# Output projection stage: block-major MIX scratch layout, and the post-norm, residual add and output stores spread over the next token group

A Trainium2 kernel in raw Bass for eight cores, reviewed for correctness before it was run.

## The reference

~~~python
import math
import jax, jax.numpy as jnp
from jax import lax
import numpy as np
D_MODEL = 4096
BATCH = 4
SEQ = 4096
DEPTH = 1
CHUNK = 64
N_META = 16
Q_BLOCK = 128
NEG_INF = -1e30
RMS_EPS = 1e-6
MIX_WIDTH = D_MODEL
DIFF_WIDTH = MIX_WIDTH // 2
MLA_WIDTH = MIX_WIDTH - DIFF_WIDTH
DIFF_HEAD_DIM = 128
DIFF_V_DIM = 2 * DIFF_HEAD_DIM
DIFF_HEADS = DIFF_WIDTH // DIFF_V_DIM
DIFF_QK_WIDTH = DIFF_HEADS * 2 * DIFF_HEAD_DIM
MLA_NOPE = 128
MLA_ROPE = 64
MLA_V_DIM = 128
MLA_HEADS = MLA_WIDTH // MLA_V_DIM
Q_LORA = 1536
KV_LORA = 512
ROPE_THETA = 10000.0
IN_SIZES = (DIFF_QK_WIDTH, DIFF_QK_WIDTH, DIFF_WIDTH, DIFF_WIDTH,
            Q_LORA, KV_LORA, MLA_ROPE, MLA_WIDTH)
IN_WIDTH = sum(IN_SIZES)
kernel_name = 'hybrid_diffattn_mla_meta_chunk_causal'
def _rms_norm(x, g):
    xf = x.astype(jnp.float32)
    y = xf * lax.rsqrt(jnp.mean(xf * xf, axis=-1, keepdims=True) + RMS_EPS)
    return (y * g.astype(jnp.float32)).astype(x.dtype)
def _rope(x, cos, sin):
    half = x.shape[-1] // 2
    x1, x2 = x[..., :half], x[..., half:]
    c = cos.astype(x.dtype)
    s = sin.astype(x.dtype)
    return jnp.concatenate([x1 * c - x2 * s, x1 * s + x2 * c], axis=-1)
def _alibi_slopes(n_heads):
    return 2.0 ** (-8.0 * jnp.arange(1, n_heads + 1, dtype=jnp.float32) / n_heads)
def _chunk_id(pos):
    return jnp.where(pos < N_META, 0, (pos - N_META) // CHUNK + 1)
def _chunk_causal_mask(q_pos, k_pos):
    return _chunk_id(k_pos)[None, :] <= _chunk_id(q_pos)[:, None]
def _sweep(attend, q_arrays, pos):
    meta_out = attend(tuple(q[:, :N_META] for q in q_arrays), pos[:N_META], N_META)
    total = pos.shape[0]
    n_blk = (total - N_META) // Q_BLOCK
    def to_blocks(q):
        r = q[:, N_META:]
        r = r.reshape((r.shape[0], n_blk, Q_BLOCK) + r.shape[2:])
        return jnp.moveaxis(r, 1, 0)
    blocks = tuple(to_blocks(q) for q in q_arrays)
    pos_blocks = pos[N_META:].reshape(n_blk, Q_BLOCK)
    out = lax.map(lambda xs: attend(xs[:-1], xs[-1], total), blocks + (pos_blocks,))
    out = jnp.moveaxis(out, 0, 1)
    out = out.reshape((out.shape[0], n_blk * Q_BLOCK) + out.shape[3:])
    return jnp.concatenate([meta_out, out], axis=1)
def _diff_attention(q, k, v, lam, pos, slopes):
    scale = DIFF_HEAD_DIM ** -0.5
    def attend(qb, q_pos, n_keys):
        (qb,) = qb
        kb = k[:, :n_keys]
        vb = v[:, :n_keys]
        k_pos = pos[:n_keys]
        dist = jnp.abs(q_pos[:, None] - k_pos[None, :]).astype(jnp.float32)
        bias = -slopes[:, None, None] * dist[None]
        s = jnp.einsum('bqhmd,bkhmd->bmhqk', qb, kb,
                       preferred_element_type=jnp.float32) * scale + bias
        s = jnp.where(_chunk_causal_mask(q_pos, k_pos), s, NEG_INF)
        p = jax.nn.softmax(s, axis=-1)
        w = p[:, 0] - lam * p[:, 1]
        return jnp.einsum('bhqk,bkhe->bqhe', w.astype(vb.dtype), vb)
    return _sweep(attend, (q,), pos)
def _mla_attention(q_nope, q_rope, k_nope, k_rope, v, pos):
    scale = (MLA_NOPE + MLA_ROPE) ** -0.5
    def attend(qb, q_pos, n_keys):
        qn, qr = qb
        k_pos = pos[:n_keys]
        s = (jnp.einsum('bqhd,bkhd->bhqk', qn, k_nope[:, :n_keys], preferred_element_type=jnp.float32)
             + jnp.einsum('bqhr,bkr->bhqk', qr, k_rope[:, :n_keys], preferred_element_type=jnp.float32)) * scale
        s = jnp.where(_chunk_causal_mask(q_pos, k_pos), s, NEG_INF)
        p = jax.nn.softmax(s, axis=-1)
        vb = v[:, :n_keys]
        return jnp.einsum('bhqk,bkhe->bqhe', p.astype(vb.dtype), vb)
    return _sweep(attend, (q_nope, q_rope), pos)
def _hybrid_layer(h, pos, cos, sin, slopes, lambda_init, norm_pre, w_in,
                  lq1, lk1, lq2, lk2, subln, g_cq, g_ckv, w_uq, w_ukv, w_out, norm_post):
    b, l, _ = h.shape
    u = _rms_norm(h, norm_pre)
    z = jnp.einsum('bld,de->ble', u, w_in)
    points = []
    acc = 0
    for size in IN_SIZES[:-1]:
        acc += size
        points.append(acc)
    dq, dk, dv, dg, cq, ckv, kr, mg = jnp.split(z, points, axis=-1)
    dq = dq.reshape(b, l, DIFF_HEADS, 2, DIFF_HEAD_DIM)
    dk = dk.reshape(b, l, DIFF_HEADS, 2, DIFF_HEAD_DIM)
    dv = dv.reshape(b, l, DIFF_HEADS, DIFF_V_DIM)
    f32 = jnp.float32
    lam = (jnp.exp(jnp.sum(lq1.astype(f32) * lk1.astype(f32)))
           - jnp.exp(jnp.sum(lq2.astype(f32) * lk2.astype(f32))) + lambda_init)
    oa = _diff_attention(dq, dk, dv, lam, pos, slopes)
    oa = _rms_norm(oa, subln) * (1.0 - lambda_init)
    out_a = oa.reshape(b, l, DIFF_WIDTH) * jax.nn.silu(dg)
    cq = _rms_norm(cq, g_cq)
    q = jnp.einsum('blr,re->ble', cq, w_uq).reshape(b, l, MLA_HEADS, MLA_NOPE + MLA_ROPE)
    q_nope, q_rope = q[..., :MLA_NOPE], q[..., MLA_NOPE:]
    q_rope = _rope(q_rope, cos[:, None, :], sin[:, None, :])
    ckv = _rms_norm(ckv, g_ckv)
    kv = jnp.einsum('blr,re->ble', ckv, w_ukv).reshape(b, l, MLA_HEADS, MLA_NOPE + MLA_V_DIM)
    k_nope, v = kv[..., :MLA_NOPE], kv[..., MLA_NOPE:]
    k_rope = _rope(kr, cos, sin)
    ob = _mla_attention(q_nope, q_rope, k_nope, k_rope, v, pos)
    out_b = ob.reshape(b, l, MLA_WIDTH) * jax.nn.silu(mg)
    mix = jnp.concatenate([out_a, out_b], axis=-1)
    y = jnp.einsum('ble,ed->bld', mix, w_out)
    return h + _rms_norm(y, norm_post)
def setup_inputs(seed: int = 0) -> dict:
    key = jax.random.key(seed)
    ks = jax.random.split(key, 16)
    f32 = jnp.float32
    nrm = lambda k, shape, s: jax.random.normal(k, shape, f32) * s
    gain = lambda k, shape: 1.0 + 0.02 * jax.random.normal(k, shape, f32)
    return {
        'x': nrm(ks[0], (BATCH, SEQ, D_MODEL), 1.0),
        'meta_tokens': nrm(ks[1], (N_META, D_MODEL), 1.0),
        'norm_pre': gain(ks[2], (DEPTH, D_MODEL)),
        'w_in': nrm(ks[3], (DEPTH, D_MODEL, IN_WIDTH), D_MODEL ** -0.5),
        'diff_lambda_q1': nrm(ks[4], (DEPTH, DIFF_HEAD_DIM), 0.1),
        'diff_lambda_k1': nrm(ks[5], (DEPTH, DIFF_HEAD_DIM), 0.1),
        'diff_lambda_q2': nrm(ks[6], (DEPTH, DIFF_HEAD_DIM), 0.1),
        'diff_lambda_k2': nrm(ks[7], (DEPTH, DIFF_HEAD_DIM), 0.1),
        'diff_subln': gain(ks[8], (DEPTH, DIFF_V_DIM)),
        'mla_norm_q': gain(ks[9], (DEPTH, Q_LORA)),
        'mla_norm_kv': gain(ks[10], (DEPTH, KV_LORA)),
        'w_uq': nrm(ks[11], (DEPTH, Q_LORA, MLA_HEADS * (MLA_NOPE + MLA_ROPE)), Q_LORA ** -0.5),
        'w_ukv': nrm(ks[12], (DEPTH, KV_LORA, MLA_HEADS * (MLA_NOPE + MLA_V_DIM)), KV_LORA ** -0.5),
        'w_out': nrm(ks[13], (DEPTH, MIX_WIDTH, D_MODEL), MIX_WIDTH ** -0.5),
        'norm_post': gain(ks[14], (DEPTH, D_MODEL)),
    }
def reference(x, meta_tokens, norm_pre, w_in, diff_lambda_q1, diff_lambda_k1, diff_lambda_q2,
              diff_lambda_k2, diff_subln, mla_norm_q, mla_norm_kv, w_uq, w_ukv, w_out, norm_post):
    b = x.shape[0]
    meta = jnp.broadcast_to(meta_tokens[None].astype(x.dtype), (b, N_META, x.shape[-1]))
    h = jnp.concatenate([meta, x], axis=1)
    total = h.shape[1]
    pos = jnp.arange(total, dtype=jnp.int32)
    inv_freq = 1.0 / (ROPE_THETA ** (jnp.arange(0, MLA_ROPE, 2, dtype=jnp.float32) / MLA_ROPE))
    ang = pos.astype(jnp.float32)[:, None] * inv_freq[None, :]
    cos, sin = jnp.cos(ang), jnp.sin(ang)
    slopes = _alibi_slopes(DIFF_HEADS)
    for layer in range(DEPTH):
        lambda_init = 0.8 - 0.6 * math.exp(-0.3 * layer)
        h = _hybrid_layer(h, pos, cos, sin, slopes, lambda_init, norm_pre[layer], w_in[layer],
                          diff_lambda_q1[layer], diff_lambda_k1[layer], diff_lambda_q2[layer],
                          diff_lambda_k2[layer], diff_subln[layer], mla_norm_q[layer],
                          mla_norm_kv[layer], w_uq[layer], w_ukv[layer], w_out[layer], norm_post[layer])
    return h[:, N_META:]
~~~

## The kernel before

This version passed the check below.

Parts that the change does not touch are left out, as marked.

~~~python
from contextlib import ExitStack
import numpy as np
import concourse.bass as bass
import concourse.mybir as mybir
from concourse.bass_utils import run_bass_kernel_spmd
F32 = mybir.dt.float32
BF16 = mybir.dt.bfloat16
AF = mybir.ActivationFunctionType
ALU = mybir.AluOpType
AX = mybir.AxisListType
ENGS = ['pe', 'act', 'dve', 'pool', 'sp']
SEM_CAP = 12000
DEBUG = False
class T:
    __slots__ = ('name', 'w', 'r')
    def __init__(self, name=''):
        self.name = name
        self.w = None
        self.r = []
class Op:
    __slots__ = ('eng', 'fn', 'raw', 'oth', 'dma', 'key', 'sig', 'sem', 'val', 'name')
class Prog:
# ... lines 23 to 90 left out
    def emit(self, stack):
# ... lines 92 to 100 left out
        def newsem(tag):
            nsem[0] += 1
            return stack.enter_context(nc.semaphore(f"s{nsem[0]}_{tag}"))
# ... lines 104 to 124 left out
        self.nsem = nsem[0]
        handles = {'pe': 'tensor', 'act': 'scalar', 'dve': 'vector', 'pool': 'gpsimd', 'sp': 'sync'}
        with nc.Block() as block:
            for e in ENGS:
                ops = self.ops[e]
                def body(eng, ops=ops):
                    waited = {}
                    for op in ops:
                        w = {}
                        for d in need[id(op)]:
                            k = d.sem.num
                            if k not in w or w[k][1] < d.val:
# ... lines 137 to 144 left out
                        if op.dma:
                            if not isinstance(ins, (list, tuple)):
                                ins = [ins]
                            assert len(ins) == op.dma, (op.name, len(ins), op.dma)
                            for i in ins:
                                i.then_inc(op.sem, 16)
# ... lines 151 to 154 left out
class Arena:
# ... lines 156 to 161 left out
    def alloc(self, free_shape, dtype, name=''):
# ... lines 163 to 170 left out
        a = a[:, 0:n]
        if len(free_shape) == 2:
            a = a.rearrange("p (a b) -> p a b", a=free_shape[0])
        elif len(free_shape) == 3:
            a = a.rearrange("p (a b c) -> p a b c", a=free_shape[0], b=free_shape[1])
        return a
# ... lines 177 to 179 left out
    def at(self, lo, free_shape, dtype):
# ... lines 181 to 185 left out
        for a, b, o in self.recs:
            if a < lo + nbytes and lo < b:
                t.r += [r for r in list(o.r) + [o.w] if r is not None and r not in t.r]
        self.recs.append((lo, lo + nbytes, t))
        self.place[id(t)] = (lo, (nbytes + 63) // 64 * 64)
        return ap, t
    def flat(self, t, dtype):
        lo, n = self.place[id(t)]
        return self.base[:, lo // 4:(lo + n) // 4].bitcast(dtype)
    def fit(self, holes, free_shape, dtype):
# ... lines 196 to 207 left out
class Rot:
# ... lines 209 to 211 left out
    def next(self):
        it = self.items[self.i % len(self.items)]
        self.i += 1
        return it
D = 4096
KC = 32
NTOK = 4112
NOWN = 2048
INW = 12352
C_DQ, C_DK, C_DV, C_DG, C_CQ, C_CKV, C_KR, C_MG = 0, 2048, 4096, 6144, 8192, 9728, 10240, 10304
EPS = 1e-6
NEG = -30000.0
ARENA_BYTES = 207 * 1024
SLAB_COLS = [c0 + 256 * i for c0, n in ((C_DQ, 8), (C_DK, 8), (C_DV, 8), (C_DG, 8), (C_CQ, 6), (C_CKV, 2), (C_MG, 8)) for i in range(n)]
SLAB_OF = {c0: i for i, c0 in enumerate(SLAB_COLS)}
def _blocks(par):
    return [8 * j + 2 * i + o for j in range(4) for o in (1 - par, par) for i in range(4)]
def build_nc():
    nc = bass.Bass("TRN2", target_bir_lowering=False)
    dk = "ExternalOutput" if DEBUG else "Internal"
    def din(name, shape, dt=F32):
        return nc.dram_tensor(name, list(shape), dt, kind="ExternalInput").ap()
    def dscr(name, shape, dt):
        return nc.dram_tensor(name, list(shape), dt, kind=dk).ap()
    xT = din("xT", [8, 128, 32, 512])
    xTm = din("xTm", [128, 32, 16])
    xo = din("xo", [NOWN, D])
    w_in = din("w_in", [48, 128, 8192])
    w_kr = din("w_kr", [128, 4096])
    w_uq = din("w_uq", [128, 36864])
    w_ukv = din("w_ukv", [128, 16384])
    w_out = din("w_out", [8, 128, 16384])
    gpre_d = din("gpre", [128, 32])
    gcq_d = din("gcq", [128, 12])
    gckv_d = din("gckv", [128, 4])
    gsub_d = din("gsub", [1, 256])
    gpost_d = din("gpost", [1, D])
    lam4_d = din("lam4", [4, 128])
    ident_d = din("ident", [128, 128])
    cosk_d = din("cosk", [128, NTOK])
    sink_d = din("sink", [128, NTOK])
    cosq_d = din("cosq", [128, NOWN])
    sinq_d = din("sinq", [128, NOWN])
    abias_d = din("abias", [128, 8 * 33 * 9])
    b2d_d = din("b2d", [128, 18 * 128])
    out_d = nc.dram_tensor("out", [NOWN, D], F32, kind="ExternalOutput").ap()
    QD = dscr("QD", [16, 128, NOWN], BF16)
    KD = dscr("KD", [16, 128, NTOK], BF16)
    VD = dscr("VD", [NTOK, 2048], BF16)
    GD = dscr("GD", [NOWN, 2048], F32)
    QN = dscr("QN", [16, 128, NOWN], BF16)
    QR = dscr("QR", [8, 128, NOWN], BF16)
    KN = dscr("KN", [16, 128, NTOK], BF16)
    KR = dscr("KR", [128, NTOK], BF16)
    VM = dscr("VM", [NTOK, 2048], BF16)
    GM = dscr("GM", [NOWN, 2048], F32)
    MIX = dscr("MIX", [32, 128, NOWN], BF16)
    CK = dscr("CK", [4, 128, NTOK], BF16)
    CQ = dscr("CQ", [12, 128, NOWN], BF16)
    UT = dscr("UT", [4, 128, 32, 512], BF16)
    RP = dscr("RP", [4, 512], F32)
    WOB = nc.dram_tensor("WOB", [16, 128, 8192], BF16, kind="Internal").ap()
    stack = ExitStack()
    with stack:
        arena_t = stack.enter_context(nc.sbuf_tensor("arena", [128, ARENA_BYTES // 4], F32))
        ps_t = stack.enter_context(nc.psum_tensor("ps", [128, 4096], F32))
        P = Prog(nc)
        bank = [ps_t[:, i * 512:(i + 1) * 512] for i in range(8)]
        Tb = [T(f"bank{i}") for i in range(8)]
        dram_T = {}
        def DT(*key):
            t = dram_T.get(key)
            if t is None:
                t = T(str(key))
                dram_T[key] = t
            return t
        A = Arena(arena_t[:], ARENA_BYTES)
        identf = A.alloc([128], F32)
        identb = A.alloc([128], BF16)
        onesb = A.alloc([128], BF16)
        onesf = A.alloc([128], F32)
        gpre = A.alloc([32], F32)
        gcq = A.alloc([12], F32)
        gckv = A.alloc([4], F32)
        gsubB = A.alloc([256], F32)
        lams = A.alloc([8], F32)
        epsc = A.alloc([1], F32)
        Tc = T("consts")
        Tlam = T("lam")
        const_base = A.off
        P.add('sp', lambda e: [e.dma_start(out=dst, in_=src) for dst, src in ((gpre, gpre_d), (identf, ident_d), (gcq, gcq_d), (gckv, gckv_d), (gsubB, gsub_d.partition_broadcast(128)))],
              writes=[Tc], dma=5, key='c')
        P.add('dve', lambda e: e.tensor_copy(out=identb, in_=identf), reads=[Tc], writes=[Tc])
        P.add('dve', lambda e: e.memset(onesb, 1.0), writes=[Tc])
        P.add('dve', lambda e: e.memset(onesf, 1.0), writes=[Tc])
# ... lines 307 to 309 left out
        holes = stage_a(nc, P, A, bank, Tb, DT, dict(
            xT=xT, xTm=xTm, w_in=w_in, w_kr=w_kr, w_uq=w_uq, w_ukv=w_ukv, KD=KD, VD=VD, GD=GD, QD=QD, QN=QN, QR=QR, KN=KN, KR=KR, VM=VM, GM=GM,
            CK=CK, CQ=CQ, UT=UT, RP=RP, epsc=epsc, onesb=onesb, onesf=onesf, identf=identf, gpre=gpre, gcq=gcq, gckv=gckv, gsubB=gsubB, Tc=Tc,
            lams=lams, Tlam=Tlam, lam4_d=lam4_d, cosk_d=cosk_d, sink_d=sink_d, cosq_d=cosq_d, sinq_d=sinq_d))
        cC = stage_c(nc, P, A, bank, Tb, DT, dict(MIX=MIX, xo=xo, gpost_d=gpost_d, out_d=out_d, WOB=WOB))
        left, keep = stage_b(nc, P, A, bank, Tb, DT, holes, cC, dict(ps=ps_t[:],
            identb=identb, onesb=onesb, Tc=Tc, neglam=neglam, Tlam=Tlam,
            abias_d=abias_d, b2d_d=b2d_d,
            QD=QD, KD=KD, VD=VD, GD=GD, QN=QN, QR=QR, KN=KN, KR=KR, VM=VM, GM=GM, MIX=MIX, w_out=w_out, WOB=WOB))
        cC['main'](const_base, left, keep)
        P.barrier()
        P.emit(stack)
        print("semaphores used:", P.nsem, "ops:", {e: len(P.ops[e]) for e in ENGS})
    return nc
def stage_a(nc, P, A, bank, Tb, DT, c):
    xT, xTm, w_in, w_kr, w_uq, w_ukv = c['xT'], c['xTm'], c['w_in'], c['w_kr'], c['w_uq'], c['w_ukv']
    KD, VD, GD, QD, QN, QR, KN, KR, VM, GM = (c[k] for k in ['KD', 'VD', 'GD', 'QD', 'QN', 'QR', 'KN', 'KR', 'VM', 'GM'])
    CK, CQ, UT, RP = c['CK'], c['CQ'], c['UT'], c['RP']
# ... lines 328 to 349 left out
    SSB = 7
    sqb = [None]
    def lam_of():
# ... lines 353 to 356 left out
        lw4 = lamw.rearrange("p (a b) -> p a b", a=4)
        P.add('sp', lambda e: [e.dma_start(out=lt4[:, i, :], in_=c['lam4_d'][i:i + 1, :].partition_broadcast(128)) for i in range(4)], writes=[Tlt], dma=4, key='lam')
        P.add('dve', lambda e: e.memset(lams, 0.0), writes=[Tlam])
        for i in range(2):
            P.add('dve', lambda e, i=i: e.tensor_mul(out=lw4[:, i, :], in0=lt4[:, 2 * i, :], in1=lt4[:, 2 * i + 1, :]), reads=[Tlt], writes=[Tlw])
            P.add('dve', lambda e, i=i: e.reduce_sum(out=lams[:, i:i + 1], in_=lw4[:, i, :], axis=AX.X), reads=[Tlw], writes=[Tlam])
            P.add('act', lambda e, i=i: e.activation(out=lams[:, 2 + i:3 + i], in_=lams[:, i:i + 1], func=AF.Exp), reads=[Tlam], writes=[Tlam])
        P.add('dve', lambda e: e.tensor_sub(out=lams[:, 4:5], in0=lams[:, 3:4], in1=lams[:, 2:3]), reads=[Tlam], writes=[Tlam])
        P.add('dve', lambda e: e.tensor_scalar_add(out=lams[:, 5:6], in0=lams[:, 4:5], scalar1=-0.2), reads=[Tlam], writes=[Tlam])
    def store(dst, src, srcT, dstTs):
        P.add('sp', lambda e: e.dma_start(out=dst, in_=src), reads=[srcT], writes=dstTs, dma=1, key=('st', id(srcT)))
    def rsqrt(dst, src, inv, rT, wT):
        P.add('act', lambda e: e.activation(out=dst, in_=src, func=AF.Ln, bias=epsc[:, 0:1], scale=inv), reads=rT + [Tc], writes=[wT])
        P.add('act', lambda e: e.activation(out=dst, in_=dst, func=AF.Exp, scale=-0.5), reads=[wT], writes=[wT])
    def rtok_of(phase, t, nblk, n, row, Trow):
        b = mmb.next()
        for i in range(nblk):
            nt = min(128, n)
            P.add('pe', lambda e, i=i, nt=nt: e.matmul(bank[b][0:nt, i:i + 1], lhsT=row[:, 128 * i:128 * i + nt], rhs=identf[:, 0:1], start=True, stop=True),
                  reads=[Trow, Tc], writes=[Tb[b]])
        c0 = 16 * phase + 4 * t if t < 4 else 32
        nt = min(128, n)
        P.add('dve', lambda e: e.tensor_copy(out=rtok[0:nt, c0:c0 + nblk], in_=bank[b][0:nt, 0:nblk]), reads=[Tb[b]], writes=[Trt[phase][t]])
    def prep(phase, t, bufs, lead, q):
        mt = 2 * t + phase
        xr = Rot(bufs)
        held = []
        sm, Tsm = (Rpre[:, 512 * t:512 * t + 512], TRp[t]) if phase == 0 else (acc, Tacc)
        def load(k):
            xa, Txa = xr.next()
            P.add(q, lambda e: e.dma_start(out=xa, in_=xT[mt][:, k, :]), writes=[Txa], dma=1, key=('x', id(Txa)))
            held.append((xa, Txa))
        for k in range(lead):
            load(k)
        for k in range(32):
            if k + lead < 32:
                load(k + lead)
            xa, Txa = held.pop(0)
            if phase == 0:
                P.add('act', lambda e, xa=xa, k=k: e.activation(out=uT[:, t, k, :], in_=xa, func=AF.Copy, scale=gpre[:, k:k + 1]), reads=[Txa, Tc], writes=[TuT[t][k]])
            else:
                sb, Tsb = stb.next()
                P.add('dve', lambda e, xa=xa, sb=sb, k=k: e.tensor_scalar_mul(out=sb, in0=xa, scalar1=gpre[:, k:k + 1]), reads=[Txa, Tc], writes=[Tsb])
                store(UT[t][:, k, :], sb, Tsb, [DT('UT', t, k)])
            if k == 0:
                P.add('act', lambda e, xa=xa: e.activation(out=sm, in_=xa, func=AF.Square), reads=[Txa], writes=[Tsm])
            else:
                P.add('act', lambda e, xa=xa: e.activation(out=xa, in_=xa, func=AF.Square), reads=[Txa], writes=[Txa])
                P.add('dve', lambda e, xa=xa: e.tensor_tensor(out=sm, in0=sm, in1=xa, op=ALU.add), reads=[Txa, Tsm], writes=[Tsm])
            yield
    def stats(phase, t):
        row, Trow = (Rpre[:, 512 * t:512 * t + 512], TRp[t]) if phase == 0 else (acc, Tacc)
        P.add('pe', lambda e: e.matmul(bank[SSB], lhsT=onesf, rhs=row, start=True, stop=True), reads=[Trow, Tc], writes=[Tb[SSB]])
        rsqrt(row, bank[SSB], 1.0 / D, [Tb[SSB]], Trow)
        for _ in range(3):
            yield
        rtok_of(phase, t, 4, 512, row, Trow)
        if phase == 1:
            P.add('sp', lambda e: e.dma_start(out=RP[t:t + 1, :], in_=row[0:1, :]), reads=[Trow], writes=[DT('RP', t)], dma=1, key='rp')
        yield
    def idle(n):
        for _ in range(n):
            yield
    def load_meta():
        P.add('sp', lambda e: e.dma_start(out=acc, in_=xTm), writes=[Tacc], dma=1, key='xm')
    def prep_meta():
        x3 = acc.rearrange("p (k t) -> p k t", k=32)
# ... lines 424 to 449 left out
    def mm_fm(ti, wv, Tw, col):
# ... lines 451 to 457 left out
        return b
    def evac_scaled(b, ti, dst, dTs):
        n = ti['n']
        sb, Tsb = stb.next()
# ... lines 462 to 483 left out
    def job_kr(t, buf, Tw):
# ... lines 485 to 496 left out
        tick()
    def rotate(b, n, ck, Tck, sk, Tsk, dst, dTs, t1=None, Tt1=None):
        t2, Tt2 = fp.next()
        for q in range(4):
# ... lines 501 to 555 left out
    X, Y = slabs_of(True), slabs_of(False)
# ... lines 557 to 779 left out
def stage_b(nc, P, A, bank, Tb, DT, hl, cC, c):
    identb, Tc, neglam, Tlam = c['identb'], c['Tc'], c['neglam'], c['Tlam']
    QD, KD, VD, GD, QN, QR, KN, KR, VM, GM, MIX = (c[k] for k in ['QD', 'KD', 'VD', 'GD', 'QN', 'QR', 'KN', 'KR', 'VM', 'GM', 'MIX'])
    w_out, WOB = c['w_out'], c['WOB']
    ps_all = c['ps']
    VP = 260
# ... lines 786 to 794 left out
    Ks.append(A.fit(e1, [NTOK], BF16))
    Qs.append(A.fit(e1, [NOWN], BF16))
    abias, Tab = A.fit(q0_, [8 * 33 * 9], F32)
    b2d, Tb2 = A.fit(q1_, [18 * 128], BF16)
# ... lines 799 to 801 left out
    for _ in range(2):
        Ks.append(fit([NTOK], BF16))
        Qs.append(fit([NOWN], BF16))
    (wost, Twost) = fit([2, 32, 256], BF16)
    KRT, Tkr = fit([NTOK], BF16)
    KRT2, Tkr2 = fit([NTOK], BF16)
    QRb = Rot([fit([NOWN], BF16) for _ in range(2)])
    KTb, Vb, QTb = Rot(Ks), Rot(Vs), Rot(Qs)
    PT = Rot([fit([512], BF16) for _ in range(8)])
# ... lines 811 to 831 left out
    OB = [3, 4, 5, 6]
    TB = 7
    def load_kt(src, rT):
        buf, Tk = KTb.next()
        P.add('pool', lambda e: e.dma_start(out=buf, in_=src), reads=rT, writes=[Tk], dma=1, key=('kt', id(Tk)))
        return buf, Tk
    def load_qt(src, rot, rT):
        buf, Tq = rot.next()
        P.add('pool', lambda e: e.dma_start(out=buf, in_=src), reads=rT, writes=[Tq], dma=1, key=('qt', id(Tq)))
        return buf, Tq
    def load_v(src, col0, parts, rT):
# ... lines 843 to 850 left out
        def fn(e):
# ... lines 852 to 856 left out
            return ins
        P.add('pool', fn, reads=rT, writes=[Tv], dma=3 * parts, key=('v', id(Tv)))
        return vb, vm, Tv
    tiles = []
    def make_unit(src, hb, scale, G, mid_fin, end_fin, pre=None):
        mla = hb is None
        E = 128 if mla else 256
        seq = [(None, None)] + [(p, w) for p in range(2 * G + 2) for w in range(2)]
        for idx, (p, own) in enumerate(seq):
# ... lines 866 to 871 left out
            qbs = [1] if p == 2 * G + 1 else [0, 1]
            mask_qb = p - 2 * G if (p is not None and p >= 2 * G) else None
            st = {}
            def qk(st=st, k0=k0, nk=nk, qbs=qbs, mask_qb=mask_qb, own=own):
                sbk = Sb.next()
                st['sbk'] = sbk
                S = bank[sbk]
                q0 = 128 * qbs[0]
                for m in range(2):
# ... lines 881 to 885 left out
                    if mask_qb is not None:
# ... lines 887 to 892 left out
                        for tb_ in tabs:
                            steps.append((identb, b2d[:, tb_ * 128:(tb_ + 1) * 128], [Tb2, Tc], 128 * mask_qb, 128 * mask_qb + 128))
                    for i, (lh, rh, rT, a, b_) in enumerate(steps):
                        P.add('pe', lambda e, lh=lh, rh=rh, a=a, b_=b_, m=m, i=i, n=len(steps): e.matmul(S[0:nk, 256 * m + a:256 * m + b_], lhsT=lh, rhs=rh, start=(i == 0), stop=(i == n - 1)),
                              reads=rT, writes=[Tb[sbk]])
            def ex(st=st, nk=nk, qbs=qbs, mt=mt):
# ... lines 899 to 905 left out
                elif hb == 0:
                    segs = [([qb], 0 if qb == 0 else 8) for qb in qbs]
                else:
                    segs = [(qbs, hb)]
                for qs, col in segs:
                    if len(qs) == 2:
                        o_, i_ = pt[0:nk, :], bank[sbk][0:nk, :]
                    else:
                        o_, i_ = P3[0:nk, :, 128 * qs[0]:128 * qs[0] + 128], S3[0:nk, :, 128 * qs[0]:128 * qs[0] + 128]
                    if col is None:
                        P.add('act', lambda e, o_=o_, i_=i_: e.activation(out=o_, in_=i_, func=AF.Exp, scale=scale), reads=[Tb[sbk]], writes=[Tpt])
                    else:
                        ci_ = (G * 33 + mt) * 9 + col
                        P.add('act', lambda e, o_=o_, i_=i_, ci_=ci_: e.activation(out=o_, in_=i_, func=AF.Exp, bias=abias[0:nk, ci_:ci_ + 1], scale=scale),
                              reads=[Tb[sbk], Tab], writes=[Tpt])
            def pv(qb, st=st, nk=nk, mt=mt, first=first, p=p, own=own):
                pt, Tpt = st['pt'], st['Tpt']
                vb, vm, Tv = src['V']
                if True:
                    last = p == 2 * G + qb and own == 1
                    for m in range(2):
                        o = m * (VP // 2) if mla else 0
                        rhs = vm[0:16, o:o + E + 1] if mt == 0 else vb[:, mt - 1, o:o + E + 1]
                        P.add('pe', lambda e, m=m, qb=qb, rhs=rhs, last=last: e.matmul(bank[OB[2 * qb + m]][:, 0:E + 1], lhsT=pt[0:nk, 256 * m + 128 * qb:256 * m + 128 * qb + 128], rhs=rhs, start=first, stop=last),
                              reads=[Tv, Tpt], writes=[Tb[OB[2 * qb + m]]])
            post = [None, None]
            if p == 2 * G and own == 1:
                post[0] = mid_fin
            elif p == 2 * G + 1 and own == 1:
                post[1] = end_fin
            tiles.append(dict(qk=qk, ex=ex, pv=pv, qbs=qbs, post=post, pre=(pre if first else None)))
    def load_gate(src, G, col0, kind):
        g, Tg = gate.next()
        sv = src[256 * G:256 * G + 256, col0:col0 + 256].rearrange("(b p) e -> p b e", p=128)
        P.add('sp', lambda e: e.dma_start(out=g, in_=sv), reads=[DT(kind, 256 * G + 128 * i, col0 // 256) for i in range(2)], writes=[Tg], dma=1, key=('g', id(Tg)))
        return g, Tg
    def transposes(us, row0, G):
        pb = bank[TB].bitcast(BF16)
        for qb in range(2):
            ob, Tob = us['ob'][qb]
            for eh in range(2):
                P.add('pe', lambda e, ob=ob, eh=eh, qb=qb: e.transpose(out=pb[:, eh * 256 + qb * 128:eh * 256 + qb * 128 + 128], in_=ob[:, eh * 128:eh * 128 + 128], identity=identb),
                      reads=[Tob, Tc], writes=[Tb[TB]])
        ms, Tms = mst.next()
        P.add('dve', lambda e: e.tensor_copy(out=ms, in_=pb[:, 0:512]), reads=[Tb[TB]], writes=[Tms])
        dst = MIX[row0:row0 + 2].rearrange("c p t -> p c t")[:, :, 256 * G:256 * G + 256]
        P.add('sp', lambda e: e.dma_start(out=dst, in_=ms.rearrange("p (c t) -> p c t", c=2)), reads=[Tms], writes=[DT('MIX', row0, G)], dma=1, key=('ms', id(Tms)))
    sc_d = 128.0 ** -0.5
    sc_m = 192.0 ** -0.5
    pres = []
    gates = []
    def unit_pre(u):
        def pre():
            gates_ahead(u + 3)
            if u % 8 == 3 and pres:
                pres.pop(0)()
            if u == 122:
                i = KTb.i % 4
                room = [Ks[i], Ks[(i + 1) % 4], Vs[Vb.i % 2]]
                cC['early'](room, (wost, Twost))
            if u == 126:
                cC['late']()
        return pre
    for h in range(8):
        src = {}
        def pre_d(h=h, src=src):
            src['K'] = [load_kt(KD[2 * h + m], [DT('KD', g0, h, m) for g0, _ in kvt]) for m in range(2)]
            src['Q'] = [load_qt(QD[2 * h + m], QTb, [DT('QD', 512 * t, h, m) for t in range(4)]) for m in range(2)]
            src['V'] = load_v(VD, h * 256, 1, [DT('VD', g0, h) for g0 in blks])
            if h == 0:
                load_tables()
            if h == 6:
                load_kr()
            if h == 7:
                clear_kr()
        pres.append(pre_d)
        for G in range(8):
            us = {'o': {}, 'ob': {}}
            def fin(qb, us=us, h=h, G=G):
                if qb == 0:
                    us['ss'] = ss.next()
                sst, Tss = us['ss']
                r, Tr = rr.next()
                o, To = Of.next()
                us['o'][qb] = (o, To)
                b0, b1 = OB[2 * qb], OB[2 * qb + 1]
                both = ps_all[:, b0 * 512:b0 * 512 + 1024].rearrange("p (m c) -> p m c", m=2)
                P.add('dve', lambda e: e.reciprocal(out=r[:, 0:2].rearrange("p (m c) -> p m c", m=2), in_=both[:, :, 256:257]), reads=[Tb[b0], Tb[b1]], writes=[Tr])
                P.add('dve', lambda e: e.tensor_scalar(out=o, in0=bank[b1][:, 0:256], scalar1=r[:, 1:2], scalar2=neglam, op0=ALU.mult, op1=ALU.mult), reads=[Tb[b1], Tr, Tlam], writes=[To])
                P.add('dve', lambda e: e.scalar_tensor_tensor(out=o, in0=bank[b0][:, 0:256], scalar=r[:, 0:1], in1=o, op0=ALU.mult, op1=ALU.add), reads=[Tb[b0], Tr, To], writes=[To])
                P.add('dve', lambda e: e.tensor_tensor(out=sqj, in0=o, in1=o, op=ALU.mult), reads=[To], writes=[Tsqj])
                P.add('dve', lambda e: e.reduce_sum(out=sst[:, qb:qb + 1], in_=sqj, axis=AX.X), reads=[Tsqj], writes=[Tss])
            def rs(us=us):
                sst, Tss = us['ss']
                P.add('act', lambda e: e.activation(out=sst[:, 0:2], in_=sst[:, 0:2], func=AF.Ln, bias=epsc[:, 0:1], scale=1.0 / 256), reads=[Tss, Tep], writes=[Tss])
                P.add('act', lambda e: e.activation(out=sst[:, 2:4], in_=sst[:, 0:2], func=AF.Exp, scale=-0.5), reads=[Tss], writes=[Tss])
            def gated(us=us):
                sst, Tss = us['ss']
                g, Tg = us['g']
                for qb in range(2):
                    o, To = us['o'][qb]
                    ob, Tob = Ob16.next()
                    us['ob'][qb] = (ob, Tob)
                    P.add('dve', lambda e, qb=qb, o=o, ob=ob: e.scalar_tensor_tensor(out=ob, in0=o, scalar=sst[:, 2 + qb:3 + qb], in1=g[:, qb, :], op0=ALU.mult, op1=ALU.mult),
                          reads=[To, Tss, Tg], writes=[Tob])
            def mid(fin=fin):
# ... lines 1012 to 1018 left out
    for hp in range(8):
# ... lines 1020 to 1028 left out
        for G in range(8):
            us = {'ob': {}}
            def fin(qb, us=us, hp=hp, G=G):
                g, Tg = us['g']
                r, Tr = rr.next()
                ob, Tob = Ob16.next()
                us['ob'][qb] = (ob, Tob)
                b0 = OB[2 * qb]
                both = ps_all[:, b0 * 512:b0 * 512 + 1024].rearrange("p (m c) -> p m c", m=2)
                P.add('dve', lambda e: e.reciprocal(out=r[:, 0:2].rearrange("p (m c) -> p m c", m=2), in_=both[:, :, 128:129]), reads=[Tb[b0], Tb[b0 + 1]], writes=[Tr])
                for m in range(2):
                    bk = OB[2 * qb + m]
                    P.add('dve', lambda e, m=m, bk=bk: e.scalar_tensor_tensor(out=ob[:, 128 * m:128 * m + 128], in0=bank[bk][:, 0:128], scalar=r[:, m:m + 1], in1=g[:, qb, 128 * m:128 * m + 128], op0=ALU.mult, op1=ALU.mult),
                          reads=[Tb[bk], Tr, Tg], writes=[Tob])
            def mid(fin=fin):
                fin(0)
# ... lines 1045 to 1050 left out
    deferred = []
    n = len(tiles)
    pres.pop(0)()
    gate_at = [0]
    def gates_ahead(upto):
        while gate_at[0] < min(upto, len(gates)):
            gates[gate_at[0]]()
            gate_at[0] += 1
    def start(t):
        if t['pre'] is not None:
            t['pre']()
        t['qk']()
    def run_pv(i, qb):
        t = tiles[i]
        t['pv'](qb)
        if t['post'][qb] is not None:
            for d, f in t['post'][qb]():
                deferred.append((i + d, f))
            deferred.sort(key=lambda x: x[0])
    LOOK = 2
    LAG = 3
    behind = []
    for i in range(min(LOOK, n)):
        start(tiles[i])
    for i, t in enumerate(tiles):
        if i + LOOK < n:
            start(tiles[i + LOOK])
        t['ex']()
        if 0 in t['qbs']:
            run_pv(i, 0)
            behind.append(i)
            if len(behind) > LAG:
                run_pv(behind.pop(0), 1)
        else:
            while behind:
                run_pv(behind.pop(0), 1)
            run_pv(i, 1)
        while deferred and deferred[0][0] <= i:
            deferred.pop(0)[1]()
    return [f for _, f in deferred], [A.place[id(t)] for _, t in (Ob16.items[(Ob16.i - 1) % 6], Ob16.items[(Ob16.i - 2) % 6], mst.items[mst.i % 3])]
def stage_c(nc, P, A, bank, Tb, DT, c):
    MIX, gpost_d, out_d, WOB, xo = c['MIX'], c['gpost_d'], c['out_d'], c['WOB'], c['xo']
    mix3 = MIX.rearrange("c p t -> p c t")
    mixs, wsl, taken = [], [], []
    NR = 30
    def load_mix(slot, tb, part):
        m, Tm = mixs[slot]
        a, b = (0, NR) if part == 0 else (NR, 32)
        P.add('sp', lambda e: e.dma_start(out=m[:, a:b, :], in_=mix3[:, a:b, 128 * tb:128 * tb + 128]), reads=[DT('MIX', r, tb // 2) for r in range(a, b, 2)], writes=[Tm[part]], dma=1, key=('mix', slot, part))
    def load_w(s):
        buf, Tw = wsl[s % 4]
        P.add('pool', lambda e: e.dma_start(out=buf.rearrange("p k n -> p (k n)"), in_=WOB[s % 16]), reads=[DT('WOB', s % 16)], writes=[Tw], dma=1, key=('wo', s % 4))
    def early(room, wost):
        for i in range(2):
            wsl.append((wost[0][:, i], heir(wost[1])))
            load_w(i)
        taken.append(A.place[id(wost[1])])
        for buf in room:
            flat = buf[0] if len(buf) == 2 else A.flat(buf[-1], BF16)
            taken.append(A.place[id(buf[-1])])
            for j in range(flat.shape[-1] // 4096):
                mixs.append((flat[:, 4096 * j:4096 * j + 4096].rearrange("p (k t) -> p k t", k=32), [heir(buf[-1]), heir(buf[-1])]))
        assert len(mixs) == 4
        for s in range(4):
            load_mix(s, s, 0)
    def late():
        for s in range(4):
            load_mix(s, s, 1)
    def main(base, extra, keep):
        holes, at = [], base
        for lo, n in sorted(taken + keep):
            holes.append((at, lo))
            at = lo + n
        holes.append((at, A.nbytes))
        fit = lambda shape, dt: A.fit(holes, shape, dt)
        for i in range(2):
            wsl.append(fit([32, 256], BF16))
        load_w(2)
        load_w(3)
        Y = [[fit([512], F32) for _ in range(8)] for _ in range(4)]
        gp = [fit([512], F32) for _ in range(8)]
        xr = Rot([fit([512], F32) for _ in range(8)])
        junk, Tjunk = fit([256], BF16)
        ssy = [fit([16], F32) for _ in range(4)]
        rsy = [fit([2], F32) for _ in range(4)]
        print("stage C room left", sum(b - a for a, b in holes))
        mmb = Rot([0, 1, 2, 3, 4, 5, 6])
        for i in range(8):
            P.add('act', lambda e, i=i: e.dma_start(out=gp[i][0], in_=gpost_d[:, 512 * i:512 * i + 512].partition_broadcast(128)), writes=[gp[i][1]], dma=1, key=('gp', i))
        def block(slot, s):
            n = s % 16
            w, Tw = wsl[s % 4]
            m, Tm = mixs[slot]
            b = mmb.next()
            for k in range(32):
                P.add('pe', lambda e, k=k: e.matmul(bank[b][:, 0:256], lhsT=m[:, k, :], rhs=w[:, k, :], start=(k == 0), stop=(k == 31)), reads=[Tw, Tm[0 if k < NR else 1]], writes=[Tb[b]])
            y, Ty = Y[slot][n // 2]
            y = y[:, 256 * (n % 2):256 * (n % 2) + 256]
            P.add('dve', lambda e: e.tensor_copy(out=y, in_=bank[b][:, 0:256]), reads=[Tb[b]], writes=[Ty])
            if n == 0:
                P.add('dve', lambda e: e.memset(ssy[slot][0], 0.0), writes=[ssy[slot][1]])
            P.add('act', lambda e: e.activation(out=junk, in_=y, func=AF.Square, accum_out=ssy[slot][0][:, n:n + 1]), reads=[Ty], writes=[Tjunk, ssy[slot][1]])
        def load_x(tb):
            out = []
            for i in range(8):
                x, Tx = xr.next()
                P.add('act', lambda e, x=x, i=i: e.dma_start(out=x, in_=xo[128 * tb:128 * tb + 128, 512 * i:512 * i + 512]), writes=[Tx], dma=1, key=('xr', id(Tx)))
                out.append((x, Tx))
            return out
        def final(slot, tb, xs_):
            ss, Tss = ssy[slot]
            r, Tr = rsy[slot]
            P.add('dve', lambda e: e.reduce_sum(out=r[:, 0:1], in_=ss, axis=AX.X), reads=[Tss], writes=[Tr])
            P.add('dve', lambda e: e.tensor_scalar(out=r[:, 0:1], in0=r[:, 0:1], scalar1=1.0 / D, scalar2=EPS, op0=ALU.mult, op1=ALU.add), reads=[Tr], writes=[Tr])
            P.add('act', lambda e: e.activation(out=r[:, 0:1], in_=r[:, 0:1], func=AF.Sqrt), reads=[Tr], writes=[Tr])
            P.add('dve', lambda e: e.reciprocal(out=r[:, 1:2], in_=r[:, 0:1]), reads=[Tr], writes=[Tr])
            for i in range(8):
                y, Ty = Y[slot][i]
                x, Tx = xs_[i]
                P.add('dve', lambda e, y=y, i=i: e.scalar_tensor_tensor(out=y, in0=y, scalar=r[:, 1:2], in1=gp[i][0], op0=ALU.mult, op1=ALU.mult), reads=[Ty, Tr, gp[i][1]], writes=[Ty])
                P.add('dve', lambda e, y=y, x=x: e.tensor_tensor(out=y, in0=y, in1=x, op=ALU.add), reads=[Ty, Tx], writes=[Ty])
                P.add('sp', lambda e, y=y, i=i: e.dma_start(out=out_d[128 * tb:128 * tb + 128, 512 * i:512 * i + 512], in_=y), reads=[Ty], writes=[DT('out', tb, i)], dma=1, key=('yo', slot, i))
        for g in range(4):
            tail = 4 if g == 3 else 2
            for n in range(16 - tail):
                s = 16 * g + n
                for slot in range(4):
                    block(slot, s)
                    if s == 0 and slot == 1:
                        for f in extra:
                            f()
                if s + 4 < 64:
                    load_w(s + 4)
            for slot in range(4):
                xs_ = load_x(4 * g + slot)
                for n in range(16 - tail, 16):
                    block(slot, 16 * g + n)
                if g < 3:
                    for part in range(2):
                        load_mix(slot, 4 * g + 4 + slot, part)
                final(slot, 4 * g + slot, xs_)
            for n in range(16 - tail, 16):
                if 16 * g + n + 4 < 64:
                    load_w(16 * g + n + 4)
    return dict(early=early, late=late, main=main)
def _tables(par):
    order = _blocks(par)
    pos = np.zeros(NTOK, np.int64)
    pos[:16] = np.arange(16) - 16
    for n, g in enumerate(order):
        pos[16 + 128 * n:16 + 128 * (n + 1)] = 128 * g + np.arange(128)
    inv_freq = (1.0 / (10000.0 ** (np.arange(0, 64, 2, dtype=np.float32) / 64.0))).astype(np.float32)
    ang = (pos + 16).astype(np.float32)[:, None] * inv_freq[None, :]
    cos = np.cos(ang).astype(np.float32)
    sin = np.sin(ang).astype(np.float32)
    p = np.arange(128)
    sign = np.where((p % 64) < 32, -1.0, 1.0).astype(np.float32)
    cosk = np.ascontiguousarray(cos[:, p % 32].T)
    sink = np.ascontiguousarray(sin[:, p % 32].T * sign[:, None])
    own = np.concatenate([np.arange(16 + 1024 * j + 512, 16 + 1024 * (j + 1)) for j in range(4)])
    cosq = np.ascontiguousarray(cosk[:, own])
    sink = np.ascontiguousarray(sink[p ^ 32])
    sinq = np.ascontiguousarray(sink[:, own])
    slopes = (2.0 ** (-(np.arange(1, 9, dtype=np.float32)))).astype(np.float32)
    kl = np.arange(128)
    kpos = np.zeros((33, 128), np.int64)
    kpos[0] = np.where(kl < 16, kl - 16, -16)
    for n, g in enumerate(order):
        kpos[1 + n] = 128 * g + kl
    abias = np.zeros((128, 8, 33, 9), np.float32)
    for G in range(8):
# ... lines 1222 to 1241 left out
def make_in_maps(x, meta_tokens, norm_pre, w_in, diff_lambda_q1, diff_lambda_k1, diff_lambda_q2, diff_lambda_k2,
# ... lines 1243 to 1261 left out
    for c in range(8):
# ... lines 1263 to 1267 left out
        m['xTm'] = np.ascontiguousarray(meta.reshape(16, 32, 128).transpose(2, 1, 0))
        m['xo'] = np.ascontiguousarray(np.concatenate([xs[16 + 1024 * j + 512:16 + 1024 * (j + 1)] for j in range(4)]))
        maps.append(m)
    return maps
_NC_CACHE = {}
# ... lines 1273 to 1287 left out
~~~

## The change

The MIX scratch is laid out by 128-token block, so each partition of a stage C load reads one long contiguous run, and the transposes in stage B are ordered to match. In stage C the RMS scale is still computed once all 16 output slabs of a slot are done. For groups 0 to 2, the scaling, residual add and store now run one 512-column piece at a time for all four slots, between the matmul blocks of the next group. Residual tiles are fetched two columns ahead through the same eight buffers, and stores are batched four DMAs to one semaphore key.

~~~diff
--- before.py
+++ after.py
@@ -264,9 +264,9 @@
     KN = dscr("KN", [16, 128, NTOK], BF16)
     KR = dscr("KR", [128, NTOK], BF16)
     VM = dscr("VM", [NTOK, 2048], BF16)
     GM = dscr("GM", [NOWN, 2048], F32)
-    MIX = dscr("MIX", [32, 128, NOWN], BF16)
+    MIX = dscr("MIX", [16, 128, 4096], BF16)
     CK = dscr("CK", [4, 128, NTOK], BF16)
     CQ = dscr("CQ", [12, 128, NOWN], BF16)
     UT = dscr("UT", [4, 128, 32, 512], BF16)
     RP = dscr("RP", [4, 512], F32)
@@ -943,14 +943,14 @@
         pb = bank[TB].bitcast(BF16)
         for qb in range(2):
             ob, Tob = us['ob'][qb]
             for eh in range(2):
-                P.add('pe', lambda e, ob=ob, eh=eh, qb=qb: e.transpose(out=pb[:, eh * 256 + qb * 128:eh * 256 + qb * 128 + 128], in_=ob[:, eh * 128:eh * 128 + 128], identity=identb),
+                P.add('pe', lambda e, ob=ob, eh=eh, qb=qb: e.transpose(out=pb[:, qb * 256 + eh * 128:qb * 256 + eh * 128 + 128], in_=ob[:, eh * 128:eh * 128 + 128], identity=identb),
                       reads=[Tob, Tc], writes=[Tb[TB]])
         ms, Tms = mst.next()
         P.add('dve', lambda e: e.tensor_copy(out=ms, in_=pb[:, 0:512]), reads=[Tb[TB]], writes=[Tms])
-        dst = MIX[row0:row0 + 2].rearrange("c p t -> p c t")[:, :, 256 * G:256 * G + 256]
-        P.add('sp', lambda e: e.dma_start(out=dst, in_=ms.rearrange("p (c t) -> p c t", c=2)), reads=[Tms], writes=[DT('MIX', row0, G)], dma=1, key=('ms', id(Tms)))
+        dst = MIX[2 * G:2 * G + 2].rearrange("b p n -> p b n")[:, :, 128 * row0:128 * row0 + 256]
+        P.add('sp', lambda e: e.dma_start(out=dst, in_=ms.rearrange("p (b n) -> p b n", b=2)), reads=[Tms], writes=[DT('MIX', row0, G)], dma=1, key=('ms', id(Tms)))
     sc_d = 128.0 ** -0.5
     sc_m = 192.0 ** -0.5
     pres = []
     gates = []
@@ -1089,15 +1089,14 @@
             deferred.pop(0)[1]()
     return [f for _, f in deferred], [A.place[id(t)] for _, t in (Ob16.items[(Ob16.i - 1) % 6], Ob16.items[(Ob16.i - 2) % 6], mst.items[mst.i % 3])]
 def stage_c(nc, P, A, bank, Tb, DT, c):
     MIX, gpost_d, out_d, WOB, xo = c['MIX'], c['gpost_d'], c['out_d'], c['WOB'], c['xo']
-    mix3 = MIX.rearrange("c p t -> p c t")
     mixs, wsl, taken = [], [], []
     NR = 30
     def load_mix(slot, tb, part):
         m, Tm = mixs[slot]
         a, b = (0, NR) if part == 0 else (NR, 32)
-        P.add('sp', lambda e: e.dma_start(out=m[:, a:b, :], in_=mix3[:, a:b, 128 * tb:128 * tb + 128]), reads=[DT('MIX', r, tb // 2) for r in range(a, b, 2)], writes=[Tm[part]], dma=1, key=('mix', slot, part))
+        P.add('sp', lambda e: e.dma_start(out=m[:, a:b, :], in_=MIX[tb][:, 128 * a:128 * b].rearrange("p (k t) -> p k t", k=b - a)), reads=[DT('MIX', r, tb // 2) for r in range(a, b, 2)], writes=[Tm[part]], dma=1, key=('mix', slot, part))
     def load_w(s):
         buf, Tw = wsl[s % 4]
         P.add('pool', lambda e: e.dma_start(out=buf.rearrange("p k n -> p (k n)"), in_=WOB[s % 16]), reads=[DT('WOB', s % 16)], writes=[Tw], dma=1, key=('wo', s % 4))
     def early(room, wost):
@@ -1134,10 +1133,9 @@
         ssy = [fit([16], F32) for _ in range(4)]
         rsy = [fit([2], F32) for _ in range(4)]
         print("stage C room left", sum(b - a for a, b in holes))
         mmb = Rot([0, 1, 2, 3, 4, 5, 6])
-        for i in range(8):
-            P.add('act', lambda e, i=i: e.dma_start(out=gp[i][0], in_=gpost_d[:, 512 * i:512 * i + 512].partition_broadcast(128)), writes=[gp[i][1]], dma=1, key=('gp', i))
+        P.add('act', lambda e: [e.dma_start(out=gp[i][0], in_=gpost_d[:, 512 * i:512 * i + 512].partition_broadcast(128)) for i in range(8)], writes=[g[1] for g in gp], dma=8, key='gp')
         def block(slot, s):
             n = s % 16
             w, Tw = wsl[s % 4]
             m, Tm = mixs[slot]
@@ -1149,47 +1147,70 @@
             P.add('dve', lambda e: e.tensor_copy(out=y, in_=bank[b][:, 0:256]), reads=[Tb[b]], writes=[Ty])
             if n == 0:
                 P.add('dve', lambda e: e.memset(ssy[slot][0], 0.0), writes=[ssy[slot][1]])
             P.add('act', lambda e: e.activation(out=junk, in_=y, func=AF.Square, accum_out=ssy[slot][0][:, n:n + 1]), reads=[Ty], writes=[Tjunk, ssy[slot][1]])
-        def load_x(tb):
-            out = []
-            for i in range(8):
-                x, Tx = xr.next()
-                P.add('act', lambda e, x=x, i=i: e.dma_start(out=x, in_=xo[128 * tb:128 * tb + 128, 512 * i:512 * i + 512]), writes=[Tx], dma=1, key=('xr', id(Tx)))
-                out.append((x, Tx))
-            return out
-        def final(slot, tb, xs_):
+        def load_x(tb, i):
+            x, Tx = xr.next()
+            P.add('act', lambda e: e.dma_start(out=x, in_=xo[128 * tb:128 * tb + 128, 512 * i:512 * i + 512]), writes=[Tx], dma=1, key=('xr', id(Tx)))
+            return x, Tx
+        def scale_of(slot):
             ss, Tss = ssy[slot]
             r, Tr = rsy[slot]
             P.add('dve', lambda e: e.reduce_sum(out=r[:, 0:1], in_=ss, axis=AX.X), reads=[Tss], writes=[Tr])
             P.add('dve', lambda e: e.tensor_scalar(out=r[:, 0:1], in0=r[:, 0:1], scalar1=1.0 / D, scalar2=EPS, op0=ALU.mult, op1=ALU.add), reads=[Tr], writes=[Tr])
             P.add('act', lambda e: e.activation(out=r[:, 0:1], in_=r[:, 0:1], func=AF.Sqrt), reads=[Tr], writes=[Tr])
             P.add('dve', lambda e: e.reciprocal(out=r[:, 1:2], in_=r[:, 0:1]), reads=[Tr], writes=[Tr])
-            for i in range(8):
-                y, Ty = Y[slot][i]
-                x, Tx = xs_[i]
-                P.add('dve', lambda e, y=y, i=i: e.scalar_tensor_tensor(out=y, in0=y, scalar=r[:, 1:2], in1=gp[i][0], op0=ALU.mult, op1=ALU.mult), reads=[Ty, Tr, gp[i][1]], writes=[Ty])
-                P.add('dve', lambda e, y=y, x=x: e.tensor_tensor(out=y, in0=y, in1=x, op=ALU.add), reads=[Ty, Tx], writes=[Ty])
-                P.add('sp', lambda e, y=y, i=i: e.dma_start(out=out_d[128 * tb:128 * tb + 128, 512 * i:512 * i + 512], in_=y), reads=[Ty], writes=[DT('out', tb, i)], dma=1, key=('yo', slot, i))
+        def final(slot, i, xt):
+            r, Tr = rsy[slot]
+            y, Ty = Y[slot][i]
+            x, Tx = xt
+            P.add('dve', lambda e: e.scalar_tensor_tensor(out=y, in0=y, scalar=r[:, 1:2], in1=gp[i][0], op0=ALU.mult, op1=ALU.mult), reads=[Ty, Tr, gp[i][1]], writes=[Ty])
+            P.add('dve', lambda e: e.tensor_tensor(out=y, in0=y, in1=x, op=ALU.add), reads=[Ty, Tx], writes=[Ty])
+        def put(g, slots, i, key):
+            P.add('sp', lambda e: [e.dma_start(out=out_d[512 * g + 128 * s:512 * g + 128 * s + 128, 512 * i:512 * i + 512], in_=Y[s][i][0]) for s in slots],
+                  reads=[Y[s][i][1] for s in slots], writes=[DT('out', g, i, slots)], dma=len(slots), key=key)
+        def column(g, i):
+            for slot in range(4):
+                final(slot, i, xq.pop(0))
+            put(g, (0, 1, 2, 3), i, ('yo', i))
+            if i < 6:
+                for slot in range(4):
+                    xq.append(load_x(4 * g + slot, i + 2))
+        xq = []
         for g in range(4):
             tail = 4 if g == 3 else 2
             for n in range(16 - tail):
                 s = 16 * g + n
+                if g > 0 and n % 2 == 0 and n < 14:
+                    column(g - 1, n // 2 + 1)
                 for slot in range(4):
                     block(slot, s)
                     if s == 0 and slot == 1:
                         for f in extra:
                             f()
                 if s + 4 < 64:
                     load_w(s + 4)
+            if g < 3:
+                for i in range(2):
+                    for slot in range(4):
+                        xq.append(load_x(4 * g + slot, i))
+            else:
+                column(2, 7)
             for slot in range(4):
-                xs_ = load_x(4 * g + slot)
+                if g == 3:
+                    xs_ = [load_x(12 + slot, i) for i in range(8)]
                 for n in range(16 - tail, 16):
                     block(slot, 16 * g + n)
+                scale_of(slot)
                 if g < 3:
                     for part in range(2):
                         load_mix(slot, 4 * g + 4 + slot, part)
-                final(slot, 4 * g + slot, xs_)
+                else:
+                    for i in range(8):
+                        final(slot, i, xs_[i])
+                        put(3, (slot,), i, 'yl')
+            if g < 3:
+                column(g, 0)
             for n in range(16 - tail, 16):
                 if 16 * g + n + 4 < 64:
                     load_w(16 * g + n + 4)
     return dict(early=early, late=late, main=main)
~~~

## The check

The check is the build for the chip, then a run in the instruction-level simulator with its race detector on. The run must end, and the outputs must be finite and agree with the reference within bounds. The ways it can end:

A. it passes
B. a data race: two accesses to the same memory (SBUF, PSUM or DRAM) that nothing orders, a PSUM bank conflict among them
C. a semaphore race: a wait that different increments can meet, or an increment or clear that is not ordered with a wait and can change what the wait sees
D. deadlock or hang: instructions wait on each other for ever, whether the build finds the cycle, the simulator stops, or the run times out
E. NaN or inf turns up in an output or on the way
F. wrong values: finite, but they differ from the reference by more than the check allows
G. a read of memory that was never written or still holds another tile's data, or an access out of bounds
H. the build refuses the kernel: no space, an operand or instruction that the hardware rules do not allow, or a check of the builder such as low-precision accumulation
I. the chip stops the program with an error

## The review, before the run

**MIX layout.** The transpose output now starts at `qb * 256 + eh * 128`. The split `"p (b n) -> p b n", b=2` therefore gives b = qb and n = 128·eh + t.
- The store goes to blocks 2G and 2G+1, columns `128 * row0:128 * row0 + 256`. Chunk row0+eh of block 2G+qb lands at column 128·(row0+eh). The largest row0 is 30, which ends at 4096.
- The load takes `MIX[tb][:, 128 * a:128 * b]` split with k = b−a, so t = 128 and m[:, k, :] is chunk k, as before.
- Dependency keys still agree: the writer uses `DT('MIX', row0, G)` and the reader uses even r with `tb // 2`. Columns 0..3839 and 3840..4095 separate part 0 from part 1. The early loads may overlap a store of row 30 in the same block, but the bytes are disjoint.

**Y reuse.** This is the main hazard, because column(g−1, i) now runs inside group g.
- Before slab n (even), the code runs column n//2+1, and the blocks then write Y[.][n//2].
- Column 0 runs at the end of group g−1. In groups 1 and 2, n = 0, 2, …, 12 gives columns 1..7.
- In group 3, `range(12)` gives columns 1..6, and `column(2, 7)` follows before slabs 12..15 write Y[.][6] and Y[.][7].
- Every column is finished and stored before its overwrite is programmed. `put` lists all four Y trackers as reads, so the next `tensor_copy` waits for the whole store.

**rsy and ssy.** `scale_of(slot)` for group g comes after the tail slabs, later than column(g−1, 7), so r[:, 1:2] stays valid. The `memset` of ssy at n = 0 follows the `reduce_sum` of the previous group.

**Residual queue.** Eight loads at the group end plus four in each of columns 0..5 make 32, and the pops are 8·4 = 32.
- Both sides go column by column, slots 0..3, so each pop is the right tile. The load inside `column` uses the passed g, so tb is right.
- `xr` has eight buffers. Column i frees four, and the next four loads reuse exactly those, after their `final` ops are recorded.
- Thirty-two is a multiple of eight, so group 3 starts aligned. Its eight loads per slot follow the previous slot's finals.

**Store addresses.** 512·g + 128·s equals 128·(4g+s). Groups 0..2 write 8 columns of four slots, and group 3 writes 8 per slot. All rows are covered once.

**Semaphores.**
- `gp` is one op of eight DMAs, and consumers wait for 128. The form matches the existing `dma=5, key='c'`.
- `('yo', i)` rises by 64 per group. The next put on that key follows DVE copies that waited for the earlier one, so two groups never mix on it.
- `'yl'` deserves the least trust. Thirty-two single DMAs share it in flight, 512 in all. The Trainium skill's page "DMA: Bandwidth & Descriptors" warns that an intermediate count does not say which transfer landed.
- No code needs an intermediate count: group 3 never rewrites Y after those puts, and no `DT('out', …)` key is touched again. Only the closing `P.barrier()` remains. The emit code keeps the largest value per semaphore (`w[k][1] < d.val`), which is the total. The barrier body is not shown, so a small doubt stays.

**Deadlock.** Ops depend only on earlier program entries and each engine runs in that order. The new waits among ACT loads, DVE finals and SP stores make no cycle.

**Builder and closures.** `put` returns `len(slots)` instructions and declares `dma=len(slots)`. `final`, `put` and `load_x` bind their own arguments, so late-run lambdas see the right i and slot. Buffer sizes are unchanged, and fewer semaphore keys are used.

**Numerics and uninitialised reads.** The arithmetic is the same in the same order. All 16 ssy columns, all Y pieces and all residual tiles are written before use.

Chances: A 90%, B 3%, C 3%, D 1%, E 0.5%, F 1%, G 0.5%, H 0.9%, I 0.1%.

Forecast: A.

## The result

The version passed the check. It also gave the right result on a Trainium2 chip.

## Which parts matter

Each of these was run through the same check:

- the change without its part at lines 947 to 952 (from `P.add('pe', lambda e, ob=ob, eh=eh, qb=qb: e.transpose(out=pb[:, eh * `) of the kernel before: was refused by the build ("IndexError: slice (Some(16), Some(18), None) for dimension 0 is out of range [0, 16] for [16, 128, 4096] /   line 315, in build_nc: left, keep = stage_b(nc, P, A, bank, Tb, DT, holes, cC, dict(ps=ps_t[:], /   line 1089, in stage_b: deferred.pop(0)[1]()")
- the change without its part at lines 1093 to 1099 (from `mix3 = MIX.rearrange("c p t -> p c t")`) of the kernel before: was refused by the build ("IndexError: slice (Some(0), Some(30), None) for dimension 1 is out of range [0, 16] for [128, 16, 4096] /   line 321, in build_nc: P.emit(stack) /   line 154, in emit: getattr(block, handles[e])(body)")

## Why

The change does three things: it re-lays the MIX scratch, it spreads the closing arithmetic of stage C over the next token group, and it batches DMAs on shared keys. Each holds for its own reason.

**MIX layout.** Writer and reader agree on one rule: chunk c of block b lies at `MIX[b]`, columns 128·c to 128·c+127.
- The transposes fill `pb` at `qb * 256 + eh * 128`. `"p (b n) -> p b n", b=2` therefore makes qb the block and eh the chunk within the pair.
- The store goes to `MIX[2 * G:2 * G + 2]`, columns `128 * row0:128 * row0 + 256`.
- The load reads `MIX[tb][:, 128 * a:128 * b]` with `k=b - a`, which gives t = 128.
- The trackers still match: `DT('MIX', row0, G)` on the store, even r and `tb // 2` on the load.

The two runs with a part left out bear on this. Without the writer part the build refused a slice 16 to 18 of a dimension of 16. Without the reader part it refused 0 to 30 of 16. So the new shape, the writer and the reader must change together.

Those refusals come from sizes alone and do not test the order inside a block. Suppose the new store had kept the old `eh * 256 + qb * 128`. Every shape would still fit, but block 2G would receive chunk row0 of block 2G+1 in the place of chunk row0+1. By the code that gives wrong values; not run.

**Y held over into the next group.** Blocks of slab n write `Y[slot][n // 2]`, so column n//2 of the earlier group must be finished by then.
- Column 0 runs at the end of the group.
- Before slab n (even), `column(g - 1, n // 2 + 1)` runs, so the columns stay one ahead of the overwrite.
- Groups 1 and 2 reach n = 12, hence column 7.
- Group 3 stops at n = 10, hence column 6. `column(2, 7)` then comes before slabs 12 to 15, which write pieces 6 and 7.

`put` reads all four Y trackers, so the next `tensor_copy` waits for the stores. A column placed one slab pair later would still come just before its overwrite; placed two pairs later, it would meet the new group's data in its piece. The trackers would order that faithfully, and the result would be wrong values rather than a race; not run.

**The scale.** `scale_of(slot)` overwrites `r[:, 1:2]`. It comes after column 7 of the earlier group in groups 1 and 2, and in group 3 after `column(2, 7)`. Had `column(2, 7)` come after the slot loop, it would have found group 3's scale, and group 3's data in piece 7; not run.

**Residual queue.** Eight loads at the group's end and four in each of columns 0 to 5 make 32, against 8·4 = 32 pops. Both go column by column, slots 0 to 3. Each column's loads reuse the four buffers it has just released, and the tracker on x makes them wait for the `tensor_tensor`.

**Shared keys.** `gp` needs all eight DMAs, so its consumers wait for 128. `('yo', i)` rises by 64 a group, and the next group's put follows copies that waited for the earlier one. On `'yl'` no printed line needs a value short of the total, since Y is not rewritten after those stores.

The evidence leaves some things open. No run isolates the stage C schedule or the shared keys. The body of the barrier and part of the wait code are left out, so the final wait on `'yl'` rests on the pass. No timing was shown.

## On a chip

The result on a Trainium2 chip was right as well, so for correctness little is left open beyond the inputs and the relative timing of that run. The Trainium skill's page "DMA: Bandwidth & Descriptors" says a partial count on a semaphore shared by several DMAs does not tell which data has landed. The printed code needs only full counts, but the barrier that closes the `'yl'` stores is not printed. Whether the new schedule is faster rests on nothing shown.

## The review in hindsight

The forecast was right. The step that decided it is the count under Y reuse: "Before slab n (even), the code runs column n//2+1, and the blocks then write Y[.][n//2]". It was carried through group 3, where the loop stops at 12 slabs and `column(2, 7)` has to fill the gap. The checks of the scale's lifetime and of the residual queue closed two other silent ways to go wrong.

Naming `'yl'` as the place of least trust was reasonable, because 32 DMAs share that semaphore. The review argued correctly that only the total is needed, and it kept a small doubt for the barrier it could not read.

The deadlock paragraph is brief. It states that the new waits make no cycle without stepping through one. The case to step is a residual load on the ACT queue that waits for the DVE add recorded just before it. That add needs only earlier entries, so the conclusion stands. No real flaw was found.

## What to carry to other kernels

When a scratch tensor's layout changes, write down one address rule and check the producer's order, the store, the load and the dependency keys against it. In the runs above the build caught a one-sided change only because a dimension had shrunk, so a swap inside fitting shapes needs a check by hand. When work on a buffer is moved into the next loop trip, count for every trip, the shorter last one included, that the last use comes before the overwrite. When several DMAs in flight share a semaphore, make sure that nothing waits for less than the full count, since the DMA page says a partial count does not identify which transfer landed.
